# A change to a kernel

A Trainium2 kernel in Tile for eight cores. Each change is traced through the code before it is run; then its result is given, and at the end why.

## The inputs

From the reference program:

~~~python
D_MODEL = 2048
BATCH = 1
SEQ = 256
DEPTH = 2
CHUNK = 64
N_MIXERS = 4
HEAD_DIM = 128
MIX_HEADS = D_MODEL // HEAD_DIM
DIFF_QK_DIM = HEAD_DIM // 2
Q_BLOCK = 128
N_BUCKETS = 32
BUCKET_MAX_DIST = 128
GMLP_WIDTH = D_MODEL
GMLP_BLOCK = 128
GMLP_GROUPS = MIX_HEADS
SWA_WINDOW = 128
SWA_WINDOW_CHUNKS = SWA_WINDOW // CHUNK
SWA_KV_HEADS = MIX_HEADS // 4
SSM_WIDTH = D_MODEL // 2
SSM_GROUP = 16
SSM_GROUPS = SSM_WIDTH // SSM_GROUP
SSM_STATE = 64
MEM_LEN = 256
MEM_HEADS = 4
MEM_WIDTH = MEM_HEADS * HEAD_DIM
FFN_HIDDEN = ((8 * D_MODEL // 3 + 255) // 256) * 256
A_PROJ = 2 * MIX_HEADS * 2 * DIFF_QK_DIM + MIX_HEADS * HEAD_DIM
A_OUT = MIX_HEADS * HEAD_DIM
B_PROJ = 2 * GMLP_WIDTH
B_OUT = GMLP_WIDTH
C_PROJ = (MIX_HEADS + 2 * SWA_KV_HEADS) * HEAD_DIM
C_OUT = MIX_HEADS * HEAD_DIM
D_PROJ = SSM_WIDTH
D_OUT = SSM_WIDTH
EPS = 1e-6
kernel_name = 'hybrid_chunk_causal_trunk'
~~~

## The kernel

This version passes the check below. Parts that the changes do not touch are left out, as marked.

~~~python
import numpy as np
import ml_dtypes
from contextlib import ExitStack
from concourse import mybir
import concourse.bass as bass
BF = mybir.dt.bfloat16
F32 = mybir.dt.float32
AF = mybir.ActivationFunctionType
ALU = mybir.AluOpType
AX = mybir.AxisListType
A8 = ("core_a", "core_b", "hbm")
EPS = 1e-6
T = 128
D = 2048
HID = 704
PAYO = 320
PAYX = 272
UNIT = 3072
RING = 11
NB4 = 13
def input_shard_spec():
    return {
# ... lines 23 to 35 left out
def _buckets():
    edges = [8, 12, 16, 23, 32, 46, 64, 91]
    res = []
    for rel in range(-255, 129):
        n = abs(rel)
        b = n if n < 8 else 7 + sum(n >= e for e in edges)
        res.append(b + (16 if rel > 0 else 0))
    return res
def kernel(tc, ins, outs):
    with ExitStack() as es:
        _body(tc, tc.nc, ins, outs, es)
def _body(tc, nc, ins, outs, es):
    G = [list(range(8))]
    pid = nc.partition_id()
    bf = ml_dtypes.bfloat16
    PE, ACT, DVE, POOL, SP = nc.tensor, nc.scalar, nc.vector, nc.gpsimd, nc.sync
# ... lines 52 to 63 left out
    big = es.enter_context(tc.sbuf_pool(name="big", bufs=NB4))
# ... lines 65 to 67 left out
    dp = es.enter_context(tc.tile_pool(name="dram", bufs=1, space=bass.MemoryType.DRAM))
    def mmt(name="mm"):
        return pm.tile([128, 512], F32, name=name, tag="mm")
    def tpt(name="tp"):
        return pt.tile([128, 512], F32, name=name, tag="tp")
    def tptb(name="tpb"):
        return pt.tile([128, 1024], BF, name=name, tag="tp")
    def b4(name, shape=(128, D), dt=BF):
        return big.tile(list(shape), dt, name=name, tag="b4")
    def rtile(name, shape=(128, 2, 128)):
        return resp.tile(list(shape), F32, name=name, tag="res")
    def at(shape, dt, name, **kw):
        return ap.tile(list(shape), dt, name=name, **kw)
    def ct(shape, dt, name):
        return cp.tile(list(shape), dt, name=name)
    o_all = [xp.tile([128, 8, PAYO], BF, name=f"oall{h}") for h in range(2)]
    x_all = [xp.tile([128, 8, PAYX], BF, name=f"xall{h}") for h in range(2)]
    rec = [[xp.tile([128, 8, 128], BF, name=f"rec{h}{j}") for j in range(2)] for h in range(2)]
    st_all = [xp.tile([128, 8, 2], F32, name=f"st{h}") for h in range(2)]
# ... lines 87 to 90 left out
    es.enter_context(tc.manual_schedule())
    def allgather(dst, src):
        s = sems.pop(0)
        inc = cc.remote_dma_broadcast_einops(dst, src, remote_sem=s, repeat="R p f -> S p R f")
        cc.wait_inc(s, inc, acquire=[dst])
    def alltoall(dst, src):
        s = sems.pop(0)
        inc = cc.remote_dma_broadcast_einops(dst, src, remote_sem=s, rearrange="R p S f -> S p R f")
        cc.wait_inc(s, inc, acquire=[dst])
# ... lines 100 to 102 left out
    def wdma(out, in_, limit=True, gate=None):
        i = SP.dma_start(out=out, in_=in_).ins
        n = flight["n"]
        if limit and len(hist) >= n:
            tc.add_manual_dep(i, hist[-n].name, sync_dep, reason="bound the weight queue")
        gate = gate or gate_next[0]
        if gate is not None:
            tc.add_manual_dep(i, gate.name, sync_dep, reason="let the exchange go first")
        hist.append(i)
        gate_next[0] = None
    gate_next = [None]
    def unit(name):
        return wp.tile([128, UNIT], BF, name=name, tag="ring", bufs=RING)
    def load_in(src, nblk, plan, name, limit):
        v = src[:, 0:nblk * 2048].rearrange("(k p) (s c) -> p k s c", p=128, s=nblk)
        tiles, used, where = {}, {}, {}
# ... lines 119 to 128 left out
        def get(k, s):
            t, o = where[k, s]
            return t[:, o:o + 256]
        yield get
    def load_x(src, nblk, t, limit):
        wdma(t[:], src[:, nblk * 2048:].rearrange("(k p) c -> p k c", p=128)[:, :, bass.ds((pid // 2) * 128, 128)], limit)
    def load_out(src, name, limit=True):
        r = []
        v = src.rearrange("(k p) c -> p k c", p=128)
        for q in range(2):
            t = unit(name)
            tv = t[:, 0:2560].rearrange("p (k c) -> p k c", c=256)
            wdma(tv, v[:, q * 10:q * 10 + 10, :], limit)
            r += [tv[:, k, :] for k in range(10)]
        return r
    def load_gu(l, grp, res):
        h0, h1 = ((0, 384), (384, 704))[grp]
        w = h1 - h0
        g = ins["ffn_w_gate"][l].rearrange("(k p) c -> p k c", p=128)
        u = ins["ffn_w_up"][l].rearrange("(k p) c -> p k c", p=128)
        in_b4 = l == 1 and grp == 1
        k = 0
        while k < 16:
            n = min(3 if in_b4 else 4, 16 - k)
            t = b4(f"gub{l}") if in_b4 else unit(f"gu{l}")
            tv = t[:, 0:n * 2 * w].rearrange("p (k c) -> p k c", c=2 * w)
            wdma(tv[:, :, 0:w], g[:, k:k + n, h0:h1])
            wdma(tv[:, :, w:2 * w], u[:, k:k + n, h0:h1])
            res += [tv[:, q, :] for q in range(n)]
            k += n
            yield
    def load_down(l, qs=range(6), gate=None):
        r = []
        s = ins["ffn_w_down"][l]
        for q in qs:
            t = b4(f"wd{l}_{q}")
            if q == 5:
                wdma(t[0:64, :], s[640:704, :], True, gate)
                wdma(t[64:128, :], s[576:640, :])
            else:
                wdma(t[:], s[q * 128:(q + 1) * 128, :], True, gate if q == qs[0] else None)
            r.append(t)
        return r
    xt, mt, wkv = [None, None], [None, None], [None, None]
    hT, hL, memT = [None] * 2, [None] * 2, [None] * 2
    wg, wl = [None] * 2, [None] * 2
    kshape = (128, 16, 128)
    xt[0] = b4("xt0")
    SP.dma_start(out=xt[0][:, 0:1024], in_=ins["x"][0, 0:128, 0:1024])
    cmat = ct([128, 256], BF, "cmat_sb")
    ACT.dma_start(out=cmat[:], in_=c_bf[:, :])
# ... lines 180 to 185 left out
    R_MEM, R_F, R_Q, R_K, R_SUB, R_MQ, R_MK, R_BS = 32, 0, 4, 5, 6, 7, 9, 11
# ... lines 187 to 192 left out
    def sm(out, in_):
        small.append((out, in_))
    for r, k in ((R_Q, "a_q_norm_g"), (R_K, "a_k_norm_g")):
        sm(rowsB[r:r + 1, :].rearrange("p (a b) -> p a b", a=2), ins[k][0:1, :].unsqueeze(1).to_broadcast([1, 2, 64]))
# ... lines 197 to 199 left out
    sm(rowsB[R_BS:R_BS + 2, :], ins["b_b_s"][0, :, :])
    sm(rowsB[R_F:R_F + 4, :], ins["norm_ffn_g"].rearrange("l (o p) -> (l o) p", p=128))
    sm(rb[:], ins["rel_bias"][:, :])
    sm(ohs[:], c_oh[:, :])
    for i, k in enumerate(("a_lambda_q1", "a_lambda_q2", "a_lambda_k1", "a_lambda_k2")):
        sm(lv[:, i, :], ins[k][0:1, :])
    def smalls(n):
        for _ in range(n):
            if small:
                o, i = small.pop(0)
                POOL.dma_start(out=o, in_=i)
    w0 = []
    for h in range(2):
        mt[h] = b4(f"mt{h}")
    wkv[0] = b4("wkv0", kshape)
    hT[0], hL[0] = b4("hT0", kshape), b4("hL0", kshape)
    memT[0], memT[1] = b4("memT0", kshape), b4("memT1", kshape)
    wg[0], wl[0] = b4("wg0", kshape), b4("wl0", kshape)
    wx0 = b4("wx0", kshape)
    xt[1] = b4("xt1")
    hT[1], hL[1] = b4("hT1", kshape), b4("hL1", kshape)
    wkv[1] = b4("wkv1", kshape)
    wg[1] = b4("wg1", kshape)
    def load_kv(l, gate=None):
        wdma(wkv[l][:], ins["mem_w_kv"][l].rearrange("(k p) c -> p k c", p=128), False, gate)
    smalls(14)
    x0b = []
    plan0 = [(0, 0, 0, 4), (0, 1, 0, 4), (0, 2, 0, 4), (1, 0, 4, 8), (1, 1, 4, 8), (1, 2, 4, 8),
             (2, 0, 8, 16), (3, 1, 8, 16), (2, 2, 8, 12), (3, 2, 12, 16)]
    for r in load_in(ins["a_w_in"][0], 3, plan0, "win0", False):
        if r == (0, 0) and not x0b:
            x0b.append(SP.dma_start(out=xt[0][:, 1024:2048], in_=ins["x"][0, 0:128, 1024:2048]))
        if r == (0, 2):
            SP.dma_start(out=xt[1][:], in_=ins["x"][0, 128:256, :])
        if r == (1, 2):
            SP.dma_start(out=mt[0][:], in_=ins["mem"][0, 0:128, :])
            SP.dma_start(out=mt[1][:], in_=ins["mem"][0, 128:256, :])
            load_kv(0)
        w0 = r
    load_x(ins["a_w_in"][0], 3, wx0, False)
    load_kv(1)
    epst = ct([128, 1], F32, "epst")
    DVE.memset(epst[:], EPS)
    mhalf = ct([128, 2], F32, "mhalf")
    DVE.memset(mhalf[:], -0.5)
    ones_b = ct([128, 128], BF, "ones_b")
    DVE.memset(ones_b[:], 1.0)
    ones_f = ct([128, 128], F32, "ones_f")
    DVE.memset(ones_f[:], 1.0)
    identf = ct([128, 128], F32, "identf")
    actb = [at([128, 6, 128], BF, f"actb{i}") for i in range(2)]
    for t in actb:
        POOL.memset(t[64:128, 5, :], 0.0)
    gvA = ct([128, 64], F32, "gvA")
    gm1 = ct([128, 2], F32, "gm1")
    gv = ct([128, 32], F32, "gv")
    gder = ct([128, 5], F32, "gder")
    def prep_a():
        DVE.tensor_copy(identf[:], ident)
        gp = tptb("gpa")
        PE.transpose(gp[:, 0:32], rowsA[:], ident[0:32, 0:32])
        DVE.tensor_copy(gvA[:, 0:32], gp[:, 0:32])
    def prep_m():
        gp = tptb("gpm")
        PE.transpose(gp[:, 0:32], rowsM[:], ident[0:32, 0:32])
        DVE.tensor_copy(gvA[:, 32:64], gp[:, 0:32])
    nlam = ct([128, 1], F32, "nlam")
    bias = [ct([128, 256], BF, f"bias{h}") for h in range(2)]
    bdr = dp.tile([2, 384], BF, name="bdr")
    bvec = at([2, 384], BF, "bvec", tag="m1", bufs=5)
    def prep_b():
        gp = tptb("gpb")
        PE.transpose(gp[:, 0:32], rowsB[:], ident[0:32, 0:32])
        bp = tpt("bp")
        PE.matmul(bp[0:2, 0:384], lhsT=rb[:], rhs=ohs[:], start=True, stop=True)
        DVE.tensor_copy(gv[:], gp[:, 0:32])
        ACT.activation(bvec[:], bp[0:2, 0:384], AF.Copy)
        DVE.tensor_copy(gm1[:], gvA[:, bass.ds(pid * 2 + 16, 2)])
        DVE.memset(gder[:], 0.0)
        DVE.tensor_scalar(gder[0:64, 0:1], gv[0:64, R_Q:R_Q + 1], 0.125, None, ALU.mult)
        DVE.tensor_scalar(gder[64:128, 1:2], gv[64:128, R_Q:R_Q + 1], 0.125, None, ALU.mult)
        DVE.tensor_scalar(gder[:, 2:3], gv[:, R_SUB:R_SUB + 1], 0.8, None, ALU.mult)
        DVE.tensor_scalar(gder[:, 3:5], gv[:, R_MQ:R_MQ + 2], 128.0 ** -0.5, None, ALU.mult)
    def prep_l():
        lprod = at([1, 2, 64], F32, "lprod", tag="m1", bufs=5)
        DVE.tensor_tensor(lprod[:], lv[:, 0:2, :], lv[:, 2:4, :], ALU.mult)
        lsum = at([1, 2], F32, "lsum")
        DVE.tensor_reduce(lsum[:], lprod[:], AX.X, ALU.add)
        lexp = at([1, 2], F32, "lexp")
        ACT.activation(lexp[:], lsum[:], AF.Exp)
        nlam1 = at([1, 1], F32, "nlam1")
        DVE.scalar_tensor_tensor(nlam1[:], lexp[:, 1:2], -0.2, lexp[:, 0:1], ALU.add, ALU.subtract)
        return nlam1
    def prep_c(nlam1):
        nlp = tpt("nlp")
        PE.matmul(nlp[:, 0:1], lhsT=ones_f[0:1, :], rhs=nlam1[:], start=True, stop=True)
        DVE.tensor_copy(nlam[:], nlp[:, 0:1])
    def bias_dma():
        SP.dma_start(out=bdr[:], in_=bvec[:])
        for h in range(2):
            src = bdr[h:h + 1, 0:256]
            SP.dma_start(out=bias[h][:], in_=bass.AP(src.tensor, src.offset, [[1, 128], [1, 256]]))
    def bias_mask():
        for h in range(2):
            POOL.memset(bias[h][64:128, 192:256], -1e30)
    def rstd_act(dst, src, scale):
        ACT.activation(dst, src, AF.Ln, scale=scale, bias=epst[:, 0:1])
        ACT.activation(dst, dst, AF.Exp, scale=-0.5)
    kvt, qzt = b4("kvt", (128, 4, 256), F32), b4("qzt", (128, 2, 2, 2, 128), F32)
    kT = [kvt[:, h, :].rearrange("p (a t) -> p a t", a=2) for h in range(2)]
    vv = [kvt[:, 2 + h, :] for h in range(2)]
    qz = [qzt[:, h] for h in range(2)]
    qx = [ct([128, 128], F32, f"qx{h}") for h in range(2)]
    qsel = ct([128, 128], F32, "qsel")
    toff = (pid % 2) * 64
    def eps_sel(dst, ss, mul, add):
        val = at([128, 1], F32, "epv", bufs=2)
        POOL.tensor_scalar(val[:], ss, mul, add, ALU.mult, ALU.add)
        POOL.tensor_scalar(dst, identf[:, bass.ds(toff, 64)], val[:, 0:1], None, ALU.mult)
    def tok_rstd(src, junk, sel=None):
        ss = at([128, 1], F32, "ss", bufs=2)
        ACT.activation(junk, src, AF.Square, accum_out=ss[:])
        if sel is not None:
            eps_sel(sel, ss[:], 128.0 * EPS / D, 128.0 * EPS * EPS)
        rs = at([128, 1], F32, "rs0", bufs=4)
        rstd_act(rs[:], ss[:], 1.0 / D)
        return rs
    rsx, rsm = [None, None], [None, None]
    def x_trans(h):
        tps = []
        for g in range(2):
            ps = tptb("xtp")
            for k in range(8):
                PE.transpose(ps[:, k * 128:(k + 1) * 128], xt[h][:, (g * 8 + k) * 128:(g * 8 + k + 1) * 128], ident)
            tps.append(ps)
        pieces = []
        def sub(q):
            xg, sl_ = pieces[q]
            (DVE, POOL)[h].tensor_tensor(hL[h][:, sl_, :], xg[:], hT[h][:, sl_, :], ALU.subtract)
        for q in range(4):
            g, o = q // 2, (q % 2) * 512
            xg = at([128, 4, 128], F32, "xgt", tag="t2", bufs=4)
            sl_ = slice(q * 4, q * 4 + 4)
            DVE.tensor_tensor(xg[:], tps[g][:, o:o + 512].rearrange("p (k t) -> p k t", t=128),
                              gvA[:, sl_].unsqueeze(2).to_broadcast([128, 4, 128]), ALU.mult)
            ACT.activation(hT[h][:, sl_, :], xg[:], AF.Copy)
            pieces.append((xg, sl_))
            if q > 0:
                sub(q - 1)
        sub(3)
    def x_sq(h):
        rsx[h] = tok_rstd(xt[h][:], wg[1][:].rearrange("p k t -> p (k t)"), qsel[:, h * 64:h * 64 + 64])
    ps_q, ps_v = [None, None], []
    def in_mm(h, ks, extra=()):
        if ps_q[h] is None:
            ps_q[h] = mmt("qk")
            ps_v.append(mmt("vx"))
        pv = ps_v[h][:, 0:256]
        for src, lo in ((hT, 0), (hL, 1)):
            for s in range(3 - lo):
                for k in ks:
                    if s < 2:
                        PE.matmul(ps_q[h][:, s * 256:s * 256 + 256], lhsT=src[h][:, k, :], rhs=w0(k, s),
                                  start=k == 0 and lo == 0 and s == 0, stop=k == 15 and lo == 1 and s == 1)
                    else:
                        PE.matmul(pv, lhsT=src[h][:, k, :], rhs=w0(k, 2), start=k == 0, stop=k == 15)
                    if extra:
                        extra.pop(0)()
        while extra:
            extra.pop(0)()
    ps_xq = []
    def in_mmx(h):
        if h == 0:
            ps_xq.append(mmt("xq"))
        def one(src, k):
            PE.matmul(ps_xq[0][:, h * 64:h * 64 + 64], lhsT=wx0[:, k, :], rhs=src[h][:, k, bass.ds(toff, 64)],
                      start=src is hT and k == 0, stop=src is hL and k == 15)
        return [lambda src=src, k=k: one(src, k) for src in (hT, hL) for k in range(16)]
    def in_norm(h):
        rs = rsx[h]
        ps1 = ps_q[h]
        sq = at([128, 512], F32, "sqq", tag="ft", bufs=3)
        ss = at([128, 8], F32, "ss9", bufs=2)
        ACT.activation(sq[:], ps1[:], AF.Square, scale=rs[:, 0:1])
        DVE.tensor_reduce(ss[:], sq[:].rearrange("p (g d) -> p g d", d=64), AX.X, ALU.add)
        yield
        r8 = at([128, 8], F32, "r9", bufs=2)
        rstd_act(r8[:], ss[:], 1.0 / 64)
        yield
        DVE.tensor_scalar(r8[:], r8[:], rs[:, 0:1], None, ALU.mult)
        qn = at([128, 512], F32, "qn", tag="ft", bufs=3)
        DVE.tensor_tensor(qn[:].rearrange("p (g d) -> p g d", d=64),
                          ps1[:].rearrange("p (g d) -> p g d", d=64),
                          r8[:].unsqueeze(2).to_broadcast([128, 8, 64]), ALU.mult)
        yield qn
    def v_copy(h):
        ACT.activation(vv[h], ps_v[h][:, 0:256], AF.Copy, scale=rsx[h][:, 0:1])
    def in_qt(h, qn):
        tp = tpt("qkt")
        for b in range(4):
            PE.transpose(tp[:, b * 128:(b + 1) * 128], qn[:, b * 128:(b + 1) * 128], identf[:])
        ACT.activation(kvt[:, h, :], tp[:, 256:512], AF.Copy, scale=gv[:, R_K:R_K + 1])
        for i in range(2):
            DVE.tensor_scalar(qz[h][:, :, i, :], tp[:, 0:256].rearrange("p (a t) -> p a t", t=128),
                              gder[:, i:i + 1], None, ALU.mult)
    def q_norm(l, h, px, n, dst):
        DVE.tensor_scalar(qx[h][:, 0:n], px[:, 0:n], gder[:, 3 + l:4 + l], None, ALU.mult)
        sq = at([128, 128], BF, "qsq", bufs=2)
        ACT.activation(sq[:, 0:n], px[:, 0:n], AF.Square)
        def fin():
            PE.matmul(dst, lhsT=qsel[:, 0:n], rhs=ones_f[:, 0:1], start=True, stop=False)
            PE.matmul(dst, lhsT=sq[:, 0:n], rhs=ones_b[:, 0:1], start=False, stop=True)
            r = at([128, 1], F32, "qr", bufs=2)
            DVE.tensor_scalar(r[0:n], dst, 1.0 / 128, None, ALU.mult)
            POOL.tensor_tensor(r[0:n], r[0:n], mhalf[0:n, 0:1], ALU.pow)
            return r
        return fin
    def mem_sq(h):
        rsm[h] = tok_rstd(mt[h][:], (wg, wl)[h][0][:].rearrange("p k t -> p (k t)"))
    def mem_trans(h):
        for g in range(2):
            ps = tptb("mtp")
            for k in range(8):
                PE.transpose(ps[:, k * 128:(k + 1) * 128], mt[h][:, (g * 8 + k) * 128:(g * 8 + k + 1) * 128], ident)
            dst = memT[h][:, g * 8:(g + 1) * 8, :].rearrange("p k t -> p (k t)")
            DVE.tensor_copy(dst, ps[:])
    def mem_w(l, engs, qs=range(4)):
        c = R_MEM + 16 * l
        late = {}
        for q in qs:
            sl_ = slice(q * 4, q * 4 + 4)
            eng = engs[q % len(engs)]
            gain = gvA[:, c + q * 4:c + q * 4 + 4].unsqueeze(2).to_broadcast([128, 4, 128])
            if l == 1:
                eng.tensor_tensor(wg[l][:, sl_, :], wkv[l][:, sl_, :], gain, ALU.mult)
                continue
            wf = at([128, 4, 128], F32, "wf", tag="ft", bufs=3)
            eng.tensor_tensor(wf[:], wkv[l][:, sl_, :], gain, ALU.mult)
            ACT.activation(wg[l][:, sl_, :], wf[:], AF.Copy)
            if eng in late:
                late.pop(eng)()
            late[eng] = lambda eng=eng, sl_=sl_, wf=wf: eng.tensor_tensor(wl[l][:, sl_, :], wf[:], wg[l][:, sl_, :], ALU.subtract)
        for f in late.values():
            f()
    kv_dst = {0: [[x_all[0][:, :, 0:128], x_all[1][:, :, 0:128]], [x_all[0][:, :, 128:256], x_all[1][:, :, 128:256]]],
              1: [[o_all[0][:, :, h * 128:h * 128 + 128]] for h in range(2)]}
    ps_kv = [None, None]
    def mem_mm(l, lo=(0, 1), ks=range(16)):
        if ps_kv[l] is None:
            ps_kv[l] = mmt("kvp")
        for w in lo:
            for k in ks:
                for h in range(2):
                    PE.matmul(ps_kv[l][:, h * 128:(h + 1) * 128], lhsT=memT[h][:, k, :], rhs=(wg, wl)[w][l][:, k, :],
                              start=w == 0 and k == 0 and h == 0, stop=w == 1 - l and k == 15 and h == 1)
    def mem_send(l):
        ph = at([128, 256], BF, "kvh", bufs=2)
        if l == 1:
            for h in range(2):
                DVE.tensor_scalar(ph[:, h * 128:(h + 1) * 128], ps_kv[l][:, h * 128:(h + 1) * 128], rsm[h][:, 0:1], None, ALU.mult)
            allgather(o_all[0][:, :, 0:256], ph[:])
            return
        pf = at([128, 256], F32, "kvf", tag="m1", bufs=5)
        pl = at([128, 256], BF, "kvl")
        for h in range(2):
            DVE.tensor_scalar(pf[:, h * 128:(h + 1) * 128], ps_kv[l][:, h * 128:(h + 1) * 128], rsm[h][:, 0:1], None, ALU.mult)
        ACT.activation(ph[:], pf[:], AF.Copy)
        i = DVE.tensor_tensor(pl[:], pf[:], ph[:], ALU.subtract)
        allgather(x_all[0][:, :, 0:256], ph[:])
        allgather(x_all[1][:, :, 0:256], pl[:])
        return i.ins
    kmT = [ct([128, 256], F32, f"kmT{l}") for l in range(2)]
    vm = [ct([128, 256], (F32, BF)[l], f"vm{l}") for l in range(2)]
    def mem_post(l):
        ksl = at([128, 2, 128], F32, "ksl", tag="m1", bufs=5)
        sq = at([128, 256], F32, "sqm", tag="ft", bufs=3)
        ss = at([128, 2], F32, "ssm")
        vml = vm[l][:].rearrange("p (h d) -> p h d", h=2)
        sel = lambda h, j, off: kv_dst[l][h][j][:, bass.ds((pid // 2) + off, 1), :].rearrange("p o d -> p (o d)")
        for h in range(2):
            if l == 0:
                POOL.tensor_tensor(ksl[:, h, :], sel(h, 0, 0), sel(h, 1, 0), ALU.add)
            else:
                POOL.tensor_copy(ksl[:, h, :], sel(h, 0, 0))
        POOL.tensor_tensor(sq[:], ksl[:].rearrange("p h d -> p (h d)"), ksl[:].rearrange("p h d -> p (h d)"), ALU.mult)
        DVE.tensor_reduce(ss[:], sq[:].rearrange("p (h d) -> p h d", h=2), AX.X, ALU.add)
        if l == 0:
            rstd_act(ss[:], ss[:], 1.0 / 128)
        else:
            POOL.tensor_scalar(ss[:], ss[:], 1.0 / 128, EPS, ALU.mult, ALU.add)
            POOL.tensor_tensor(ss[:], ss[:], mhalf[:], ALU.pow)
        return ksl, ss
    def mem_kn(l, ksl, ss):
        vml = vm[l][:].rearrange("p (h d) -> p h d", h=2)
        sel = lambda h, j, off: kv_dst[l][h][j][:, bass.ds((pid // 2) + off, 1), :].rearrange("p o d -> p (o d)")
        for h in range(2):
            if l == 0:
                POOL.tensor_tensor(vml[:, h, :], sel(h, 0, 4), sel(h, 1, 4), ALU.add)
            else:
                POOL.tensor_copy(vml[:, h, :], sel(h, 0, 4))
        kn = at([128, 2, 128], F32, "kn", tag="m1", bufs=5)
        DVE.tensor_tensor(kn[:], ksl[:], ss[:].unsqueeze(2).to_broadcast([128, 2, 128]), ALU.mult)
        return kn
    def mem_kt(l, kn):
        tp = (mmt, tpt)[l]("kmt")
        for h in range(2):
            PE.transpose(tp[:, h * 128:(h + 1) * 128], kn[:, h, :], identf[:])
        DVE.tensor_scalar(kmT[l][:], tp[:, 0:256], gv[:, R_MK + l:R_MK + l + 1], None, ALU.mult)
    def cross_s(l, h, r, n=128):
        s = mmt("cs")
        PE.matmul(s[0:n, 0:256], lhsT=qx[h][:, 0:n], rhs=kmT[l][:], start=True, stop=True)
        nm = at([128, 1], F32, "cnm", bufs=2)
        DVE.tensor_reduce(nm[0:n], s[0:n, 0:256], AX.X, ALU.max, negate=True)
        DVE.tensor_tensor(nm[0:n], nm[0:n], r[0:n], ALU.mult)
        e = at([128, 256], F32, "ce", tag="m1", bufs=5)
        sm_ = at([128, 1], F32, "csm", bufs=2)
        ACT.activation(e[0:n], s[0:n, 0:256], AF.Exp, bias=nm[0:n, 0:1], scale=r[0:n, 0:1], accum_out=sm_[0:n])
        return e, sm_, n
    def cross_n(e, sm_, n, dt=F32):
        DVE.reciprocal(sm_[0:n], sm_[0:n])
        p = e if dt == F32 else at([128, 256], BF, "cpb", bufs=2)
        DVE.tensor_scalar(p[0:n], e[0:n], sm_[0:n, 0:1], None, ALU.mult)
        return p, dt, n
    def cross_t(e):
        e, dt, n = e
        tp = tpt("cpt") if dt == F32 else tptb("cptb")
        for b in range(2):
            PE.transpose(tp[:, b * n:(b + 1) * n], e[0:n, b * 128:(b + 1) * 128], (identf[:] if dt == F32 else ident)[0:n, 0:n])
        pT = at([128, 256], F32, "cpT", tag="m1", bufs=5) if dt == F32 else at([128, 256], BF, "cpTb", bufs=2)
        ACT.activation(pT[:, 0:2 * n], tp[:, 0:2 * n], AF.Copy)
        return pT, n
    def cross_o(l, pT, *pays):
        pT, n = pT
        o = mmt("co")
        for b in range(2):
            PE.matmul(o[:, 0:n], lhsT=vm[l][:, b * 128:(b + 1) * 128], rhs=pT[:, b * n:(b + 1) * n], start=(b == 0), stop=(b == 1))
        for i, pay in enumerate(pays):
            if l == 0:
                DVE.tensor_copy(pay[:, 256:320], o[:, i * 64:i * 64 + 64])
            else:
                ACT.activation(pay[:, 256:320], o[:, 0:64], AF.Copy)
    def attn_s(h, hd):
        nk = h + 1
        W = nk * 128
        s = mmt("as")
        sv = s[:, 0:2 * W].rearrange("p (i k) -> p i k", i=2)
        PE.matmul(sv, lhsT=jflip, rhs=bias[hd][:, 256 - W:256].unsqueeze(1).to_broadcast([128, 2, W]), start=True, stop=False)
        for i in range(2):
            for b in range(nk):
                PE.matmul(sv[:, i, b * 128:(b + 1) * 128], lhsT=qz[h][:, hd, i, :], rhs=kT[b][:, hd, :],
                          start=False, stop=(i == 1 and b == nk - 1))
        nm = at([128, 2], F32, "anm", bufs=2)
        sm_ = at([128, 2], F32, "asm", bufs=2)
        e = at([128, 2, 256], F32, "ae", tag="t2", bufs=4)
        DVE.tensor_reduce(nm[:], sv, AX.X, ALU.max, negate=True)
        for i in range(2):
            ACT.activation(e[:, i, 0:W], sv[:, i, :], AF.Exp, bias=nm[:, i:i + 1], accum_out=sm_[:, i:i + 1])
        return e, sm_
    def attn_c(h, hd, e, sm_):
        W = (h + 1) * 128
        DVE.reciprocal(sm_[:], sm_[:])
        DVE.tensor_scalar(e[:, 1, 0:W], e[:, 1, 0:W], sm_[:, 1:2], nlam[:, 0:1], ALU.mult, ALU.mult)
        DVE.scalar_tensor_tensor(e[:, 0, 0:W], e[:, 0, 0:W], sm_[:, 0:1], e[:, 1, 0:W], ALU.mult, ALU.add)
    def attn_t(h, hd, e, aT):
        W = (h + 1) * 128
        tp = tpt("atp")
        for b in range(h + 1):
            PE.transpose(tp[:, b * 128:(b + 1) * 128], e[:, 0, b * 128:(b + 1) * 128], identf[:])
        ACT.activation(aT[:, hd, 0:h + 1, :], tp[:, 0:W].rearrange("p (b t) -> p b t", t=128), AF.Copy)
    def attn_o(h, aT):
        o = mmt("ao")
        for hd in range(2):
            for b in range(h + 1):
                PE.matmul(o[:, hd * 128:(hd + 1) * 128], lhsT=vv[b][:, hd * 128:(hd + 1) * 128], rhs=aT[:, hd, b, :],
                          start=(b == 0), stop=(b == h))
        sq = at([128, 256], BF, "aosq")
        ACT.activation(sq[:], o[:, 0:256], AF.Square)
        return o, sq
    def attn_n(h, o, sq, pay):
        PE.matmul(o[:, 256:512], lhsT=ones_b[:], rhs=sq[:], start=True, stop=True)
        r = at([128, 256], F32, "aor", tag="ft", bufs=3)
        rstd_act(r[:], o[:, 256:512], 1.0 / 128)
        return DVE.scalar_tensor_tensor(pay[:, 0:256], o[:, 0:256], gder[:, 2:3], r[:], ALU.mult, ALU.mult)
    xres = []
    def own_x():
        for h in range(2):
            ps = tptb("xop")
            for j in range(2):
                PE.transpose(ps[:, j * 128:(j + 1) * 128], xo[:, h, j * 128:(j + 1) * 128], ident)
            t = rtile(f"xres{h}")
            ACT.activation(t[:].rearrange("p j t -> p (j t)"), ps[:, 0:256], AF.Copy)
            xres.append(t)
    x1, x2 = [None, None], [None, None]
    def send_x(xn, g, dst):
        pay = at([128, PAYX], BF, "xpay", bufs=2)
        sq = at([128, 2, 128], BF, "xsq", bufs=2)
        ACT.activation(sq[:], xn[:], AF.Square)
        DVE.tensor_tensor(pay[:, 0:256].rearrange("p (j t) -> p j t", j=2), xn[:],
                          g.unsqueeze(2).to_broadcast([128, 2, 128]), ALU.mult)
        DVE.memset(pay[:, 258:PAYX], 0.0)
        def fin():
            ps = tpt("xst")
            for j in range(2):
                PE.matmul(ps[:, 0:1], lhsT=sq[:, j, :], rhs=ones_b[:, 0:1], start=(j == 0), stop=(j == 1))
            DVE.tensor_copy(pay[:, 256:257], ps[:, 0:1])
            i = DVE.tensor_tensor(pay[:, 257:258], ps[:, 0:1], pay[:, 256:257], ALU.subtract)
            allgather(dst[:], pay[:])
            return i.ins
        return fin
    def recv_rstd(src, sel=None):
        ss = at([128, 1], F32, "rss", bufs=2)
        DVE.tensor_reduce(ss[:], src[:, :, 256:258], AX.XY, ALU.add)
        rs = at([128, 1], F32, "rrs", bufs=4)
        POOL.tensor_scalar(ss[:], ss[:], 1.0 / D, EPS, ALU.mult, ALU.add)
        POOL.tensor_tensor(rs[:], ss[:], mhalf[:, 0:1], ALU.pow)
        if sel is not None:
            eps_sel(sel, ss[:], 128.0 * EPS, 0.0)
        return rs
    def outproj(h, w, res):
        oa = o_all[h]
        x1[h] = rtile("x1")
        for j in range(2):
            ps = mmt("op")
            for k in range(20):
                rhs = oa[:, k // 2, (k % 2) * 128:(k % 2) * 128 + 128] if k < 16 else oa[:, 2 * (k - 16):2 * (k - 16) + 2, 256:320]
                PE.matmul(ps[:, 0:128], lhsT=w[k][:, j * 128:(j + 1) * 128], rhs=rhs, start=(k == 0), stop=(k == 19))
            DVE.tensor_tensor(x1[h][:, j, :], ps[:, 0:128], res[:, j, :], ALU.add)
    rsbt = [None, None]
    last_pay = [None, None]
    def up_dg(rs):
        dg = at([128, 128], F32, "dg")
        DVE.tensor_scalar(dg[:], identf[:], rs[:, 0:1], None, ALU.mult)
        return dg
    def up_rb(h, dg):
        rp = tpt("rsbp")
        PE.matmul(rp[:, 0:128], lhsT=ones_f[:], rhs=dg[:], start=True, stop=True)
        rsbt[h] = at([128, 128], F32, "rsb", bufs=2)
        ACT.activation(rsbt[h][:], rp[:, 0:128], AF.Copy)
    def ffn(l, h, wgu, wdn):
        xa = x_all[h]
        act = actb[h]
# ... lines 641 to 644 left out
        def tiles(w, ps, cols):
            n = len(cols)
            for i in range(16 * n):
                k, q = i // n, i % n
                PE.matmul(ps[:, q * 128:(q + 1) * 128], lhsT=w[k][:, cols[q]:cols[q] + 128], rhs=rhs(k),
                          start=(i == 0), stop=(i == 16 * n - 1))
                if i % 16 == 15:
                    yield
# ... lines 653 to 677 left out
        for j, (c0, cw) in enumerate([(0, 128), (128, 64), (192, 64)] if l == 1 and h == 1 else [(0, 128), (128, 128)]):
# ... lines 679 to 681 left out
            pd = [mmt("dn") for _ in range(nh)]
            def part(half, ks):
                ps = pd[half]
                for k in ks:
# ... lines 686 to 712 left out
    def sum_rec(h, j, res, dst):
        s_ = at([128, 128], F32, "rsum", bufs=2)
        DVE.tensor_reduce(s_[:], rec[h][j][:].rearrange("p r t -> p t r"), AX.X, ALU.add)
        DVE.tensor_tensor(dst, s_[:], res, ALU.add)
# ... lines 717 to 720 left out
    def gmlp_load():
        SP.dma_start(out=wsl[:], in_=ins["b_w_s"][0].rearrange("g i j -> i g j"))
        SP.dma_start(out=lng[:], in_=ins["b_ln_g"][0:1, :].to_broadcast([128, 256]))
        SP.dma_start(out=lnb[:], in_=ins["b_ln_b"][0:1, :].to_broadcast([128, 256]))
    def gmlp_prep():
        tp = tptb("wst")
        for g in range(2):
            PE.transpose(tp[:, g * 128:(g + 1) * 128], wsl[:, g, :], ident)
        DVE.tensor_copy(wsT[:].rearrange("p g t -> p (g t)"), tp[:, 0:256])
        DVE.memset(wsT[64:128, :, 0:64], 0.0)
# ... lines 731 to 746 left out
    def in1_v(h, rs):
        ACT.activation(vg[h][:], ps_u[h][0][:, 0:256], AF.Gelu, scale=rs[:, 0:1])
        bs = at([128, 6], F32, "bns", bufs=2)
        DVE.bn_stats(bs[:], vg[h][:])
        mv = at([128, 2], F32, "mv", bufs=2)
        i = DVE.bn_aggr(mv[:], bs[:])
        allgather(st_all[h][:], mv[:])
        return i.ins
    def in1_u(h, rs):
        ACT.activation(uu[h][:], ps_u[h][1][:, 0:256], AF.Gelu, scale=rs[:, 0:1])
    def gmlp_ln(h):
        st = st_all[h]
        mean = st[:, :, 0:1].rearrange("p r o -> p (r o)")
        var = st[:, :, 1:2].rearrange("p r o -> p (r o)")
        mu = at([128, 1], F32, "mu", bufs=2)
        DVE.tensor_reduce(mu[:], mean, AX.X, ALU.add)
        DVE.tensor_scalar(mu[:], mu[:], 0.125, None, ALU.mult)
        dv = at([128, 8], F32, "dv", bufs=2)
        DVE.tensor_scalar(dv[:], mean, mu[:, 0:1], None, ALU.subtract)
        DVE.tensor_tensor(dv[:], dv[:], dv[:], ALU.mult)
        DVE.tensor_tensor(dv[:], dv[:], var, ALU.add)
        vs = at([128, 1], F32, "vs", bufs=2)
        DVE.tensor_reduce(vs[:], dv[:], AX.X, ALU.add)
        POOL.tensor_scalar(vs[:], vs[:], 0.125, EPS, ALU.mult, ALU.add)
        POOL.tensor_tensor(vs[:], vs[:], mhalf[:, 0:1], ALU.pow)
        return mu, vs
    def gmlp_vn(h, mu, vs):
        t1 = at([128, 256], F32, "gt1", tag="ft", bufs=3)
        DVE.scalar_tensor_tensor(t1[:], vg[h][:], mu[:, 0:1], lng[:], ALU.subtract, ALU.mult)
        vn = at([128, 256], BF, "vn")
        DVE.scalar_tensor_tensor(vn[:], t1[:], vs[:, 0:1], lnb[:], ALU.mult, ALU.add)
        return vn
    def gmlp_mm(h, vn):
        ps = mmt("gm")
        for g in range(2):
            PE.matmul(ps[:, g * 128:(g + 1) * 128], lhsT=wsT[:, g, :], rhs=vn[:, g * 128:(g + 1) * 128], start=True, stop=True)
        og = at([128, 256], BF, "og")
        for g in range(2):
            DVE.scalar_tensor_tensor(og[:, g * 128:(g + 1) * 128], ps[:, g * 128:(g + 1) * 128],
                                     gv[:, R_BS + g:R_BS + g + 1], uu[h][:, g * 128:(g + 1) * 128], ALU.add, ALU.mult)
        return og
    def gmlp_t(og, pay):
        tp = tptb("ogt")
        for g in range(2):
            PE.transpose(tp[:, g * 128:(g + 1) * 128], og[:, g * 128:(g + 1) * 128], ident)
        return ACT.activation(pay[:, 0:256], tp[:, 0:256], AF.Copy).ins
    def opay():
        return at([128, PAYO], BF, "opay", bufs=2)
    def act_set(n):
        ACT.preload_act_table_set(n)
    def run(gen, n=99):
        for _ in range(n):
            if next(gen, "end") == "end":
                break
    def x2first(h):
        x2[h] = rtile("x2")
        sum_rec(h, 0, x1[h][:, 0, :], x2[h][:, 0, :])
    def x2half(h):
        sum_rec(h, 1, x1[h][:, 1, :], x2[h][:, 1, :])
        return send_x(x2[h], gm1[:, 0:2], x_all[h])
    EXPLN = "natural_log_exp_and_others"
    act_set(EXPLN)
    prep_a()
    x_trans(0)
    in_mm(0, range(0, 4))
    x_trans(1)
    in_mm(0, range(4, 8))
    mem_sq(0)
    prep_m()
    mem_trans(0)
    in_mm(1, range(0, 4))
    mem_sq(1)
    mem_trans(1)
    mem_w(0, (DVE, POOL, DVE, DVE))
    in_mm(1, range(4, 8))
    prep_b()
    x_sq(0)
    mem_mm(0)
    gate0 = mem_send(0)
    x_sq(1)
    nl1 = prep_l()
    bias_dma()
    load_kv(1, gate0)
    wout0 = load_out(ins["a_w_out"][0], "wout0", False)
    xo = at([128, 2, 256], BF, "xo", tag="m1", bufs=5)
    SP.dma_start(out=xo[:], in_=ins["x"][0, :, bass.ds(pid * 256, 256)].rearrange("(h t) c -> t h c", h=2))
    gmlp_load()
    wgu0 = [[], []]
    g0 = load_gu(0, 0, wgu0[0])
    g1 = load_gu(0, 1, wgu0[1])
    for _ in range(3):
        next(g0)
    in_mm(0, range(8, 16), in_mmx(0))
    qg = in_norm(0)
    next(qg)
    next(qg)
    mp = mem_post(0)
    qn = next(qg)
    bias_mask()
    in_mm(1, range(8, 11), in_mmx(1))
    qf = q_norm(0, 0, ps_xq[0], 128, ps_xq[0][:, 128:129])
    kn = mem_kn(0, *mp)
    in_qt(0, qn)
    v_copy(0)
    mem_kt(0, kn)
    qr = qf()
    in_mm(1, range(11, 12))
    prep_c(nl1)
    e00 = attn_s(0, 0)
    e01 = attn_s(0, 1)
    mem_w(1, (POOL, POOL), range(4))
    ce = cross_s(0, 0, qr)
    in_mm(1, range(12, 14))
    attn_c(0, 0, *e00)
    attn_c(0, 1, *e01)
    ce = cross_n(*ce)
    in_mm(1, range(14, 16))
    qg = in_norm(1)
    next(qg)
    aT = at([128, 2, 2, 128], F32, "aT", tag="t2", bufs=4)
    attn_t(0, 0, e00[0], aT)
    attn_t(0, 1, e01[0], aT)
    pT = cross_t(ce)
    next(qg)
    qn = next(qg)
    o0, sq0 = attn_o(0, aT)
    pays = [opay(), opay()]
    cross_o(0, pT, *pays)
    gate_next[0] = attn_n(0, o0, sq0, pays[0]).ins
    next(g0)
    for _ in range(2):
        next(g1)
    allgather(o_all[0][:], pays[0][:])
    in_qt(1, qn)
    v_copy(1)
    own_x()
    mem_mm(1, (0,), range(0, 8))
    e10 = attn_s(1, 0)
    e11 = attn_s(1, 1)
    outproj(0, wout0, xres[0])
    finA = send_x(x1[0], gv[:, R_F:R_F + 2], x_all[0])
    mem_mm(1, (0,), range(8, 16))
    gate_next[0] = finA()
    for _ in range(2):
        next(g1)
    flight["n"] = 2
    wdn0 = load_down(0)
    attn_c(1, 0, *e10)
    attn_c(1, 1, *e11)
    attn_t(1, 0, e10[0], aT := at([128, 2, 2, 128], F32, "aT", tag="t2", bufs=4))
    attn_t(1, 1, e11[0], aT)
    o1, sq1 = attn_o(1, aT)
    attn_n(1, o1, sq1, pays[1])
    allgather(o_all[1][:], pays[1][:])
    fA = ffn(0, 0, wgu0, wdn0)
    run(fA, 1)
    mem_send(1)
    run(fA, 5)
    act_set("silu_and_others")
    run(fA, 5)
    gmlp_prep()
    outproj(1, wout0, xres[1])
    finB = send_x(x1[1], gv[:, R_F:R_F + 2], x_all[1])
    run(fA, 1)
    finB()
    flight["n"] = 3
    wx1 = b4("wx1", kshape)
    load_x(ins["b_w_in"][0], 2, wx1, True)
    plan1 = [(0, 1, 0, 8), (0, 1, 8, 12), (1, 1, 12, 16), (1, 0, 0, 8), (2, 0, 8, 16)]
    gw1 = load_in(ins["b_w_in"][0], 2, plan1, "win1", True)
    for _ in range(3):
        next(gw1)
    run(fA, 4)
    mp1 = mem_post(1)
    kn1 = mem_kn(1, *mp1)
    run(fA)
    wgu1 = [[], []]
    gen1 = load_gu(1, 0, wgu1[0])
    gen2 = load_gu(1, 1, wgu1[1])
    flight["n"] = 2
    gate_next[0] = last_pay[0]
    for r in gw1:
        w1 = r
    for _ in range(2):
        next(gen2)
    x2first(0)
    fB = ffn(0, 1, wgu0, wdn0)
    run(fB, 3)
    def mixer1(h, fill, loads):
        fin = x2half(h)
        fill(2)
        gate = fin()
        loads(0, gate)
        fill(3)
        act_set("gelu_and_others")
        rs = recv_rstd(x_all[h], qsel[:, 0:64])
        mm = in1_mm(h, w1, wx1)
        next(mm)
        loads(1, in1_v(h, rs))
        next(mm)
        qf = q_norm(1, h, ps_u[h][2], 64, ps_u[h][2][0:64, 64:65])
        in1_u(h, rs)
        act_set("exp_and_others")
        if h == 0:
            mem_kt(1, kn1)
        fill(1)
        qr = qf()
        mv = gmlp_ln(h)
        ce = cross_s(1, h, qr, 64)
        vn = gmlp_vn(h, *mv)
        ce = cross_n(*ce, BF)
        act_set("silu_and_others")
        fill(2)
        pT = cross_t(ce)
        og = gmlp_mm(h, vn)
        pay = opay()
        fill(2)
        cross_o(1, pT, pay)
        loads(2, gmlp_t(og, pay))
        allgather(o_all[h][:], pay[:])
        fill(2)
        outproj(h, late["wout1"], x2[h])
        fin = send_x(x1[h], gv[:, R_F + 2:R_F + 4], x_all[h])
        fill(1)
        loads(3, fin())
        to_tok(h)
    xtok = [None, None]
    def to_tok(h):
        tp = tpt("xtk")
        for j in range(2):
            PE.transpose(tp[:, j * 128:(j + 1) * 128], x1[h][:, j, :], identf[:])
        xtok[h] = rtile("xtok", (128, 256))
        ACT.activation(xtok[h][:], tp[:, 0:256], AF.Copy)
    late = {}
    def load_late(part, gate):
        gate_next[0] = gate
        if part == 0:
            flight["n"] = 3
            late["wout1"] = load_out(ins["b_w_out"][0], "wout1")
        elif part == 1:
            for _ in range(2):
                next(gen1)
        else:
            for g in ((gen1, gen1), (gen2, gen2, gen2, gen2))[part - 2]:
                next(g)
    mixer1(0, lambda n: run(fB, n), load_late)
    run(fB)
    wdn1 = []
    def load_last(part, gate):
        if part < 2:
            wdn1.extend(load_down(1, (range(0, 3), range(3, 6))[part], gate))
    x2first(1)
    fA = ffn(1, 0, wgu1, wdn1)
    run(fA, 3)
    mixer1(1, lambda n: run(fA, n), load_last)
    run(fA)
    def sum_pe(src, res, dst, w):
        ps = mmt("fs")
        for r in range(8):
            PE.matmul(ps[:, 0:w], lhsT=ident, rhs=src[:, r, :], start=(r == 0), stop=(r == 7))
        DVE.tensor_tensor(dst, ps[:, 0:w], res, ALU.add)
    def final(h, pieces):
        fo = at([128, 256], BF, "fo", bufs=2)
        for c0, w, store in pieces:
            sl_ = slice(c0, c0 + w)
            src = rec[h][c0 // 128][:, :, c0 % 128:c0 % 128 + w]
            if w == 128:
                sum_rec(h, c0 // 128, xtok[h][:, sl_], fo[:, sl_])
            else:
                sum_pe(src, xtok[h][:, sl_], fo[:, sl_], w)
            allgather(f_all[h][:, :, sl_], fo[:, sl_])
            if store is not None:
                a, b = store
                dst = outs[0][0, h * 128:(h + 1) * 128, :].rearrange("p (r f) -> p r f", r=8)
                SP.dma_start(out=dst[:, :, a:b], in_=f_all[h][:, :, a:b])
    fB = ffn(1, 1, wgu1, wdn1)
    run(fB, 7)
    final(0, [(0, 128, None), (128, 128, (0, 256))])
    run(fB)
    final(1, [(0, 128, None), (128, 64, None), (192, 64, (0, 256))])
~~~

## The check

Each version is built for the chip and then run in the instruction-level simulator with its race detector on. The run must end, and the outputs must be finite and agree with the reference within bounds. A version can fail by a data race, a semaphore race, a deadlock, NaN or inf, wrong values, a read of memory that it has not written, or a refusal by the build. The simulator fills memory that was never written with NaN and refuses most reads of bytes that still belong to an earlier tile. Tile gives a tile its slot at its first write; tiles of one tag take their slots in the order in which the code first writes them, while other ready work may be reordered; a deadlock over slots is found when the kernel is built. The race detector takes semaphore waits and drains, with what follows from them, as order. Queue order serves between TensorE's matmuls and transposes, except in the row-tile case below; on another engine it does not order a compute instruction's write after an earlier compute instruction's read, whatever the distance. It also counts as data races, when nothing orders them, two engines on one PSUM bank and 32-partition quadrant, reads included; two matmuls from different row tiles of one tiling mode into one bank and quadrant; and two Pool instructions in which different Q7 cores both read or both write the same 16 partitions, the cores being counted from each operand's start partition. A wait on an engine's compute instruction covers its earlier compute instructions. Most reads of SBUF or PSUM bytes last written under another tensor's name are refused, padding included.

## Change 1, to the kernel above

~~~diff
--- before.py
+++ after.py
@@ -235,9 +235,9 @@
             SP.dma_start(out=mt[0][:], in_=ins["mem"][0, 0:128, :])
             SP.dma_start(out=mt[1][:], in_=ins["mem"][0, 128:256, :])
             load_kv(0)
+        if r == (3, 1):
+            load_x(ins["a_w_in"][0], 3, wx0, False)
         w0 = r
-    load_x(ins["a_w_in"][0], 3, wx0, False)
-    load_kv(1)
     epst = ct([128, 1], F32, "epst")
     DVE.memset(epst[:], EPS)
     mhalf = ct([128, 2], F32, "mhalf")
@@ -350,31 +350,32 @@
     def x_sq(h):
         rsx[h] = tok_rstd(xt[h][:], wg[1][:].rearrange("p k t -> p (k t)"), qsel[:, h * 64:h * 64 + 64])
     ps_q, ps_v = [None, None], []
-    def in_mm(h, ks, extra=()):
+    def in_mm(h, ks, ss=(0, 1, 2)):
         if ps_q[h] is None:
             ps_q[h] = mmt("qk")
             ps_v.append(mmt("vx"))
         pv = ps_v[h][:, 0:256]
         for src, lo in ((hT, 0), (hL, 1)):
-            for s in range(3 - lo):
+            for s in ss[:3 - lo] if len(ss) == 3 else ss:
                 for k in ks:
                     if s < 2:
                         PE.matmul(ps_q[h][:, s * 256:s * 256 + 256], lhsT=src[h][:, k, :], rhs=w0(k, s),
                                   start=k == 0 and lo == 0 and s == 0, stop=k == 15 and lo == 1 and s == 1)
-                    else:
+                    elif lo == 0:
                         PE.matmul(pv, lhsT=src[h][:, k, :], rhs=w0(k, 2), start=k == 0, stop=k == 15)
-                    if extra:
-                        extra.pop(0)()
-        while extra:
-            extra.pop(0)()
     ps_xq = []
-    def in_mmx(h):
-        if h == 0:
-            ps_xq.append(mmt("xq"))
-        def one(src, k):
-            PE.matmul(ps_xq[0][:, h * 64:h * 64 + 64], lhsT=wx0[:, k, :], rhs=src[h][:, k, bass.ds(toff, 64)],
-                      start=src is hT and k == 0, stop=src is hL and k == 15)
-        return [lambda src=src, k=k: one(src, k) for src in (hT, hL) for k in range(16)]
+    hx = []
+    def hx_copy():
+        for src in (hT, hL):
+            t = b4("hx", kshape)
+            for h in range(2):
+                DVE.tensor_copy(t[:, :, h * 64:h * 64 + 64], src[h][:, :, bass.ds(toff, 64)])
+            hx.append(t)
+    def in_mmx():
+        ps_xq.append(mmt("xq"))
+        for i in range(2):
+            for k in range(16):
+                PE.matmul(ps_xq[0][:, 0:128], lhsT=wx0[:, k, :], rhs=hx[i][:, k, :], start=i == 0 and k == 0, stop=i == 1 and k == 15)
     def in_norm(h):
         rs = rsx[h]
         ps1 = ps_q[h]
@@ -535,9 +536,10 @@
             PE.matmul(o[:, 0:n], lhsT=vm[l][:, b * 128:(b + 1) * 128], rhs=pT[:, b * n:(b + 1) * n], start=(b == 0), stop=(b == 1))
         for i, pay in enumerate(pays):
             if l == 0:
-                DVE.tensor_copy(pay[:, 256:320], o[:, i * 64:i * 64 + 64])
+                last = DVE.tensor_copy(pay[:, 256:320], o[:, i * 64:i * 64 + 64])
             else:
-                ACT.activation(pay[:, 256:320], o[:, 0:64], AF.Copy)
+                last = ACT.activation(pay[:, 256:320], o[:, 0:64], AF.Copy)
+        return last.ins
     def attn_s(h, hd):
         nk = h + 1
         W = nk * 128
@@ -811,21 +813,27 @@
     in_mm(0, range(0, 4))
     x_trans(1)
     in_mm(0, range(4, 8))
-    mem_sq(0)
+    x_sq(0)
     prep_m()
     mem_trans(0)
     in_mm(1, range(0, 4))
+    mem_sq(0)
+    prep_b()
+    nl1 = prep_l()
+    hx_copy()
+    mem_trans(1)
     mem_sq(1)
-    mem_trans(1)
     mem_w(0, (DVE, POOL, DVE, DVE))
-    in_mm(1, range(4, 8))
-    prep_b()
-    x_sq(0)
+    bias_dma()
+    in_mm(0, range(8, 16), (0,))
+    in_mm(0, range(8, 16), (1,))
+    qg = in_norm(0)
+    next(qg)
+    next(qg)
     mem_mm(0)
+    qn = next(qg)
     gate0 = mem_send(0)
     x_sq(1)
-    nl1 = prep_l()
-    bias_dma()
     load_kv(1, gate0)
     wout0 = load_out(ins["a_w_out"][0], "wout0", False)
     xo = at([128, 2, 256], BF, "xo", tag="m1", bufs=5)
@@ -836,74 +844,72 @@
     g1 = load_gu(0, 1, wgu0[1])
     for _ in range(3):
         next(g0)
-    in_mm(0, range(8, 16), in_mmx(0))
-    qg = in_norm(0)
-    next(qg)
-    next(qg)
-    mp = mem_post(0)
-    qn = next(qg)
+    in_qt(0, qn)
+    in_mmx()
     bias_mask()
-    in_mm(1, range(8, 11), in_mmx(1))
-    qf = q_norm(0, 0, ps_xq[0], 128, ps_xq[0][:, 128:129])
-    kn = mem_kn(0, *mp)
-    in_qt(0, qn)
-    v_copy(0)
-    mem_kt(0, kn)
-    qr = qf()
-    in_mm(1, range(11, 12))
     prep_c(nl1)
     e00 = attn_s(0, 0)
     e01 = attn_s(0, 1)
-    mem_w(1, (POOL, POOL), range(4))
-    ce = cross_s(0, 0, qr)
-    in_mm(1, range(12, 14))
+    qf = q_norm(0, 0, ps_xq[0], 128, ps_xq[0][:, 128:129])
+    in_mm(0, range(8, 16), (2,))
+    v_copy(0)
     attn_c(0, 0, *e00)
+    mp = mem_post(0)
     attn_c(0, 1, *e01)
-    ce = cross_n(*ce)
-    in_mm(1, range(14, 16))
-    qg = in_norm(1)
-    next(qg)
+    kn = mem_kn(0, *mp)
+    in_mm(1, range(4, 7))
     aT = at([128, 2, 2, 128], F32, "aT", tag="t2", bufs=4)
     attn_t(0, 0, e00[0], aT)
     attn_t(0, 1, e01[0], aT)
+    qr = qf()
+    in_mm(1, range(7, 8))
+    mem_kt(0, kn)
+    o0, sq0 = attn_o(0, aT)
+    in_mm(1, range(8, 9))
+    ce = cross_s(0, 0, qr)
+    mem_w(1, (POOL, POOL), range(4))
+    pays = [opay(), opay()]
+    attn_n(0, o0, sq0, pays[0])
+    in_mm(1, range(9, 12))
+    ce = cross_n(*ce)
     pT = cross_t(ce)
-    next(qg)
-    qn = next(qg)
-    o0, sq0 = attn_o(0, aT)
-    pays = [opay(), opay()]
-    cross_o(0, pT, *pays)
-    gate_next[0] = attn_n(0, o0, sq0, pays[0]).ins
+    in_mm(1, range(12, 14))
+    gate_next[0] = cross_o(0, pT, *pays)
     next(g0)
     for _ in range(2):
         next(g1)
     allgather(o_all[0][:], pays[0][:])
+    in_mm(1, range(14, 16))
+    qg = in_norm(1)
+    for _ in range(3):
+        qn = next(qg)
+    own_x()
+    mem_mm(1, (0,), range(0, 16))
+    outproj(0, wout0, xres[0])
+    finA = send_x(x1[0], gv[:, R_F:R_F + 2], x_all[0])
     in_qt(1, qn)
     v_copy(1)
-    own_x()
-    mem_mm(1, (0,), range(0, 8))
-    e10 = attn_s(1, 0)
-    e11 = attn_s(1, 1)
-    outproj(0, wout0, xres[0])
-    finA = send_x(x1[0], gv[:, R_F:R_F + 2], x_all[0])
-    mem_mm(1, (0,), range(8, 16))
     gate_next[0] = finA()
     for _ in range(2):
         next(g1)
     flight["n"] = 2
     wdn0 = load_down(0)
+    e10 = attn_s(1, 0)
+    e11 = attn_s(1, 1)
     attn_c(1, 0, *e10)
     attn_c(1, 1, *e11)
+    fA = ffn(0, 0, wgu0, wdn0)
+    run(fA, 2)
+    mem_send(1)
     attn_t(1, 0, e10[0], aT := at([128, 2, 2, 128], F32, "aT", tag="t2", bufs=4))
     attn_t(1, 1, e11[0], aT)
+    run(fA, 1)
     o1, sq1 = attn_o(1, aT)
+    run(fA, 1)
     attn_n(1, o1, sq1, pays[1])
     allgather(o_all[1][:], pays[1][:])
-    fA = ffn(0, 0, wgu0, wdn0)
-    run(fA, 1)
-    mem_send(1)
-    run(fA, 5)
     act_set("silu_and_others")
-    run(fA, 5)
+    run(fA, 7)
     gmlp_prep()
     outproj(1, wout0, xres[1])
     finB = send_x(x1[1], gv[:, R_F:R_F + 2], x_all[1])
@@ -952,12 +958,12 @@
         fill(1)
         qr = qf()
         mv = gmlp_ln(h)
+        vn = gmlp_vn(h, *mv)
         ce = cross_s(1, h, qr, 64)
-        vn = gmlp_vn(h, *mv)
         ce = cross_n(*ce, BF)
-        act_set("silu_and_others")
         fill(2)
         pT = cross_t(ce)
+        act_set("silu_and_others")
         og = gmlp_mm(h, vn)
         pay = opay()
         fill(2)
@@ -982,8 +988,8 @@
         gate_next[0] = gate
         if part == 0:
             flight["n"] = 3
+        elif part == 1:
             late["wout1"] = load_out(ins["b_w_out"][0], "wout1")
-        elif part == 1:
             for _ in range(2):
                 next(gen1)
         else:
~~~

### Trace

1. The hunks in order.
- `load_x` for `wx0` moves inside the `load_in` loop at `r == (3, 1)`. The first `load_kv(1)` goes.
- `in_mm` gets `ss` and loses `extra`.
- `hx_copy` adds two `b4` tiles of (128, 16, 128) bf16. `in_mmx` becomes 32 matmuls of 128 columns into one `mm` bank.
- `cross_o` returns its last instruction.
- The start order changes: `x_sq(0)`, `prep_b`, `prep_l` and `bias_dma` come earlier, and `mem_trans(h)` comes before `mem_sq(h)`.
- The first mixer is reordered: `attn_s`, `q_norm`, `mem_post`, `mem_kt` and the `mm`, `tp`, `t2`, `m1`, `ft` tags.
- `fA` starts before the second attention ends. `mem_send(1)` moves.
- In `mixer1`, `gmlp_vn` and `act_set` move. `wout1` loads in part 1.

2. `wx0` and `wkv1`. The loop's last yield is `get`, and `w0 = r` still runs on every trip. `plan0` holds (3, 1), and the sibling tests (0, 2) and (1, 2) have the same form; the yield itself is left out. `load_kv(1, gate0)` still writes all of `wkv1` before `mem_w(1, ...)` reads it. The removed load was a duplicate, so no reader loses its bytes.

3. `in_mm` by hand, h = 0. Trips k 0..3 and 4..7 use all of `ss`: `ss[:3]` for hT gives s = 0, 1, 2 and `ss[:2]` for hL gives 0, 1. Then k 8..15 runs with `(0,)`, `(1,)` and `(2,)`. With `(2,)`, `elif lo == 0` skips hL, as the old `3 - lo` did. Each (k, s, source) product occurs once. For h = 1 the ranges 0-4, 4-7, 7-8, 8-9, 9-12, 12-14 and 14-16 cover 0..15 once.

4. Flags. Only k = 0, lo = 0, s = 0 has start in the qk bank. The Trainium skill says that such a start clears the bits of the whole 2 KiB bank, so s = 1 overwrites at its first matmul and then adds. The vx bank has its own start at k = 0. The stop at k = 15, lo = 1, s = 1 falls in the `(1,)` call, after the `(0,)` call. `in_norm(0)` reads after both, so the q and k sums are complete. `v_copy(0)` follows the `(2,)` call.

5. `in_mmx`. `hx_copy` writes both 64-column halves of each `hx` tile over all 16 k, after both `x_trans` calls. Its DVE copies are SBUF to SBUF at a dynamic offset of 0 or 64, as `eps_sel` uses on Pool. The matmul has K = 128, M = 128, N = 128, with start at (0, 0) and stop at (1, 15). The result holds the same products hT + hL. `q_norm` writes column 128 with start only after `px` was read into `qx` and `sq`; `fin` uses `sq`. The start clears bits but not data.

6. `b4` slots. First writes now run xt0, xt1, mt0, mt1, wkv0, wx0, hT0, hL0, hT1, hL1, wg1 (junk of `x_sq(0)`), memT0, wg0 (junk of `mem_sq(0)`), hx0, hx1, memT1, wl0. xt0 is free after `x_sq(0)` and mt0 after `mem_sq(0)`; hx0 and hx1 can take those. Does memT1 then find a slot? If junk writes hold a tile until its last use, the live set is xt1, mt1, wkv0, wx0, four h tiles, wg1, memT0, wg0 and two hx: 13, and memT1 has none.

7. The same count on the passing code tests that reading. At its `mem_trans(1)`: xt0, xt1, mt1, wkv0, wx0, wkv1, four h tiles, wg0, memT0, wl0 make 13, and memT1 would be a 14th, with xt0 waiting for a later `x_sq(0)`. That code passes with `NB4 = 13`, so the reading of step 6 counts too much. Tiles held only by values never read are the ones that can drop out: the squares' outputs in wg0, wl0 and wg1. Without these junk generations the passing peak is at `mem_w(0)`: xt0, xt1, wkv0, wx0, wkv1, four h, memT0, memT1, wg0, wl0 = 13.

8. The new code on that count. At `mem_sq(1)`: xt1, mt1, wkv0, wx0, four h, memT0, memT1, hx0, hx1 = 12, with wl0's junk 13. At `mem_w(0)`, mt1 has left: xt1, wkv0, wx0, four h, two memT, two hx, wg0, wl0 = 13. Then wkv0 leaves before `x_sq(1)` writes wg1's junk. The fit is exact, and the removal of the early `wkv1` and the earlier `x_sq(0)` are what make it. An alternative that drops only `wkv1` would leave the new order short, so a deadlock remains possible but does not follow from printed lines.

9. Later `b4` needs. After `mem_mm(0)`, wg0 and wl0 end; after `x_sq(1)`, xt1 ends. That leaves room for wkv1, kvt and qzt. hx and wx0 end at `in_mmx`.

10. `mm` banks. The pool depth is left out. Before `attn_s(0, 0)`, qk0 was read by `in_norm(0)` and kvp by `mem_send(0)`. Live are vx0, qk1, vx1, xq, and the two score tiles make six. The score tiles end at the Exp, before `kmt`, `ao` and `cs`. `kmt` ends with its scaling. The passing code also needed qk1, vx1 and two scores, with `kmt` and `cs` around them. No circular wait appears: each older bank's reader stands earlier in the code.

11. Other tags. `qn` (tag `ft`, 3) is born before `x_sq(1)` and read by `in_qt(0)`; `sqm` in `mem_post` and `aor` follow later. `bvec` is released by `bias_dma` before `kvf` and `xo` crowd `m1`; ksl, kn, ce and cpT come in turn. In `t2`, the two `ae` tiles and `aT` take three of 4.

12. Reads of small rows. `prep_b` now precedes `mem_trans(1)`; its inputs rowsB, rb and ohs come from `smalls(14)`, and Tile orders those DMAs. `gm1` reads gvA columns 16-31, written in `prep_a`. `prep_c` has nl1. `bias_mask` stays after `bias_dma` and before `attn_s`.

13. Exchanges. Does `mem_send(1)` into `o_all[0]` race with another core's `outproj(0)`? `fA` on `x_all[0]` starts only after every core's `finA`, which depends on that core's `outproj(0)`; `run(fA, 2)` precedes the send. The send's own input `ps_kv[1]` does not depend on `fA`, but it stood after `run(fA, 1)` and the same queues still carry that wait: DVE work in the payload scaling follows DVE work of `fA`. The body of `ffn` is partly left out. The number and order of exchanges match on all cores. The later `o_all[1]` gather keeps its single destination use in the first mixer.

14. `run` counts for `fA`: 2 + 1 + 1 + 7 + 1 + 4 = 16 against 1 + 5 + 5 + 1 + 4 = 16, so the loads stand at the same point. `silu_and_others` is now set after 4 steps instead of 6; the Trainium skill says that a function missing from the active set does not fault but writes wrong values, and that the compiler's pass puts a load before each activation that needs one.

15. `wout1`. Part 1 runs inside `loads(1, ...)`, before `late["wout1"]` in `outproj`. Part 0 sets `gate_next` without a DMA; part 1 overwrites it. Ring order becomes wout1, gen1, as before. In `mixer1`, `gmlp_vn` needs `mv` and nothing of `cross_s`.

16. Weighing. Arithmetic, flags, readers and gates close. The riskiest access is hx1 with memT1 and wl0 behind it in the 13 `b4` slots; the lines that close it are the earlier `x_sq(0)` and the removed `load_kv(1)`, on the count the passing code requires. The forecast is a pass, with a slot deadlock at the build as the remaining risk.

Verdict before the run: it passes the check (chance of passing: 62 in 100).

### Result

The version deadlocked.

~~~text
concourse.bass_interp.DeadlockException: Deadlock detected!
Tile wl0_163 (needed by I-462, InstActivation from kernel.py::321) is waiting for a slot of tag 'b4' of pool 'big' (bufs=13); all of that tag's slots are held by hL1_167, hT0_158, hT1_166, hx_435, hx_438, memT0_160, memT1_161, mt1_156, wg0_162, wg1_169, wkv0_157, wx0_164, xt1_165.
If the tiles on a line above must be live at the same time, raise bufs= for their tag or give some of them another tag.
Core 0, ins I-464, InstActivation from kernel.py::306 deadlocked waiting for instruction I-462, InstActivation from kernel.py::321 to complete in instruction I-464
Core 0, ins I-465, InstActivation from kernel.py::307 deadlocked waiting for instruction I-464, InstActivation from kernel.py::306 to complete in instruction I-465
Core 0, ins I-468, InstActivation from kernel.py::439 deadlocked waiting for instruction I-465, InstActivation from kernel.py::307 to start in instruction I-468
Core 0, ins I-471, InstActivation from kernel.py::439 deadlocked waiting for instruction I-468, InstActivation from kernel.py::439 to start in instruction I-471
Core 0, ins I-474, InstActivation from kernel.py::439 deadlocked waiting for instruction I-471, InstActivation from kernel.py::439 to start in instruction I-474
Core 0, ins I-475, InstTensorTensor from kernel.py::442 deadlocked waiting for instruction I-462, InstActivation from kernel.py::321 to complete in instruction I-475
Core 0, ins I-475, InstTensorTensor from kernel.py::442 deadlocked waiting for instruction I-468, InstActivation from kernel.py::439 to complete in instruction I-475
Core 0, ins I-477, InstTensorTensor from kernel.py::438 deadlocked waiting for instruction I-475, InstTensorTensor from kernel.py::442 to start in instruction I-477
Core 0, ins I-478, InstActivation from kernel.py::439 deadlocked waiting for instruction I-477, InstTensorTensor from kernel.py::438 to complete in instruction I-478
[cut]
~~~

## Trying a fix

I-462, from kernel.py::321, is the Square of `mem_sq(1)` in `tok_rstd`; its junk output is the first write of wl0, and all 13 `b4` slots are held. Step 6's reading holds: a junk write keeps the whole tile until its last use. wg1 is held from the moved `x_sq(0)` to `mem_mm(1)`, and `hx_copy` adds two tiles. hL0 is absent from the list: its last matmuls ran, and memT1 fits. wl0 is a 14th. mt1 waits for this Square, while wkv0 and wg0 wait for `mem_w(0)`, whose ACT copies (kernel.py::439) queue behind it. The message is cut. A repair has to supply one slot. Giving the junk of `x_sq(0)` to memT0, written next by `mem_trans(0)`, removes wg1 until `x_sq(1)` and keeps the new order.

~~~diff
--- before.py
+++ after.py
@@ -349,5 +349,5 @@
         sub(3)
     def x_sq(h):
-        rsx[h] = tok_rstd(xt[h][:], wg[1][:].rearrange("p k t -> p (k t)"), qsel[:, h * 64:h * 64 + 64])
+        rsx[h] = tok_rstd(xt[h][:], (memT[0], wg[1])[h][:].rearrange("p k t -> p (k t)"), qsel[:, h * 64:h * 64 + 64])
     ps_q, ps_v = [None, None], []
     def in_mm(h, ks, ss=(0, 1, 2)):
~~~

At the Square of `mem_sq(1)` the message's list loses wg1, so 12 tiles are held and wl0 is the 13th. mt1 then ends and `mem_w(0)` can free wkv0. The junk in memT0 is overwritten over all 16 k after `x_sq(0)`. wg1 starts at `x_sq(1)`, with wg0, wl0 and wkv0 gone; with wkv1, kvt and qzt the count is 12. Remaining risks are the reordered `mm` banks, the left-out part of `ffn`, and a race the deadlock hid. Chance of passing: 77 in 100.

The patched version passed the check.

The run confirms that one slot was missing and that no second fault stood behind it in the check; the patched version was not run on a chip. The patch cures the slot fault for the check and keeps the whole new order. It gives up an overlap: the copies of `mem_trans(0)` into `memT0` now wait for the Square of `x_sq(0)`. The fit stays exact, since `wl0` still needs the slot that `hL0` leaves.

## Why change 1 failed

By the rule in the check text, a tile gets its slot at its first write, and a square's unread output is such a write. Before the change, `x_sq(0)` stood after `mem_w(0)`, whose end lets `wkv0` go before `wg1` asks for a slot. There were also no `hx` tiles, and `mem_sq(1)` stood before `mem_trans(1)`.

On a chip. The build stops while the instructions are being ordered, so no program exists and nothing reaches a chip.

The trace in hindsight. Step 6 had nearly reached the cause: 13 live tiles with `wg1` and `wg0` among them, and one more wanted. It named `memT1` as stuck. The run showed `memT1` placed, because TensorE had run on through `in_mm(0, range(8, 16), (1,))` and `hL0` had left. The stuck tile was the next one, `wl0`.

Step 7 then dropped the scratch-held tiles, "the squares' outputs in wg0, wl0 and wg1", to make the unchanged kernel fit. That was assumed: the check text makes no exception for a value never read. The misfit was itself a miscount, because step 7 kept `mt1` live at the write of `memT1`. In the unchanged kernel `mem_sq(1)` stands before `mem_trans(1)`, whose transposes read `mt1` into PSUM and need no `memT1` slot. `x_trans` fills two `tp` tiles before it reads either, so that tag has at least two slots, and `mt1` can leave first. `memT1` is then the 13th tile, with `wkv1` and the scratch-held `wg0` and `wl0` counted.

Step 8 built its exact fit on that reading. It also counted `wg1` only from `x_sq(1)`, though `x_sq(0)` writes `wg1` first. In the patched version `wg1` does start at `x_sq(1)`, because the first square goes to `memT0`. Steps 8 and 16 credit the earlier `x_sq(0)` with closing the fit; it frees `xt0` but takes a slot for `wg1`, so alone it gains none. Step 16 named the risk but forecast a pass.

To carry over. When a change moves a scratch write earlier or adds tiles to a full tag, count slots from each tile's first write, scratch included, and check whether any holder's last use waits behind the blocked write.
